# A change to a kernel

A Trainium2 kernel in raw Bass. Each change is traced through the code before it is run; then its result is given, and at the end why.

## The inputs

From the reference program:

~~~python
D_MODEL = 1024
BATCH = 1
SEQ = 512
DEPTH = 2
DEC_BATCH = 8
DEC_SEQ = 8
PAST_LEN = 4096
PAGE_SIZE = 128
N_A_LAYERS = DEPTH // 2
N_B_LAYERS = DEPTH - N_A_LAYERS
SSM_GROUP_WIDTH = 16
SSM_GROUPS = D_MODEL // SSM_GROUP_WIDTH
SSM_STATE = 64
SSM_CHUNK = 128
DT_MIN = 0.001
DT_MAX = 0.1
N_HEADS = 16
HEAD_DIM = 64
N_KV = 4
HEADS_PER_KV = N_HEADS // N_KV
N_BRANCH = 3
CMP_BLOCK = 32
CMP_STRIDE = 16
CMP_HIDDEN = 256
SEL_BLOCK = 64
N_SELECT = 16
WINDOW = 512
Q_BLOCK = 128
ATTN_SCALE = HEAD_DIM ** -0.5
FORCE_SCORE = 1e4
NEG_INF = -1e30
TINY = 1e-30
N_EXPERT_GROUPS = 4
EXPERTS_PER_GROUP = 8
N_EXPERTS = N_EXPERT_GROUPS * EXPERTS_PER_GROUP
TOP_K_IN_GROUP = 2
D_EXPERT = 256
MOE_ROW_BLOCK = 128
DEEPNORM_ALPHA = (2 * DEPTH) ** 0.25
DEEPNORM_BETA = (8 * DEPTH) ** -0.25
LN_EPS = 1e-5
kernel_name = 'yoco_s5_nsa_hmoe_step'
~~~

The reference program's inputs, by name, type and shape:

~~~text
x_prompt: float32 [1, 512, 1024]
x_sample: float32 [8, 8, 1024]
state_ssm: float32 [1, 8, 64, 64, 2]
cache_cmp_kv: float32 [320, 128, 2, 4, 64]
cache_slc_kv: float32 [320, 128, 2, 4, 64]
cache_win_kv: float32 [8, 512, 2, 4, 64]
page_table: int32 [8, 32]
a_w_in: float32 [1, 1024, 1024]
a_lambda_re: float32 [1, 64, 64]
a_lambda_im: float32 [1, 64, 64]
a_log_dt: float32 [1, 64]
a_b_re: float32 [1, 64, 64, 16]
a_b_im: float32 [1, 64, 64, 16]
a_c_re: float32 [1, 64, 16, 64]
a_c_im: float32 [1, 64, 16, 64]
a_d: float32 [1, 1024]
a_w_glu: float32 [1, 1024, 2048]
kv_w: float32 [1024, 1536]
cmp_pe: float32 [2, 32, 64]
cmp_w1: float32 [2, 2048, 256]
cmp_w2: float32 [2, 256, 64]
b_w_qg: float32 [1, 1024, 1072]
b_w_o: float32 [1, 1024, 1024]
moe_w_group: float32 [2, 1024, 4]
moe_w_expert: float32 [2, 1024, 32]
moe_w_gate_up: float32 [2, 32, 1024, 512]
moe_w_down: float32 [2, 32, 256, 1024]
ln_g: float32 [2, 2, 1024]
ln_b: float32 [2, 2, 1024]
~~~

## The kernel

This version passes the check below. Parts that the changes do not touch are left out, as marked.

~~~python
from contextlib import ExitStack
import numpy as np
import concourse.bass as bass
from concourse import mybir
F32 = mybir.dt.float32
F32R = mybir.dt.float32r
BF16 = mybir.dt.bfloat16
I32 = mybir.dt.int32
U32 = mybir.dt.uint32
ALU = mybir.AluOpType
ACT = mybir.ActivationFunctionType
AX = mybir.AxisListType.X
P = 128
D = 1024
KT = D // P
SEQ = 512
DEC_B, DEC_S = 8, 8
TOK = SEQ + DEC_B * DEC_S
TILES = [(0, 128), (128, 128), (256, 128), (384, 128), (512, 64)]
NT = len(TILES)
PAST, PAGE = 4096, 128
N_POOL = 320
SG, SP_, SW, CH = 64, 64, 16, 8
NCP = SEQ // CH
NC_ = NCP + DEC_B
NH, HD, NKV, HPK = 16, 64, 4, 4
# ... lines 27 to 33 left out
NG, EPG, NE, DE = 4, 8, 32, 256
RB = 64
# ... lines 36 to 39 left out
ALPHA = (2 * 2) ** 0.25
# ... lines 41 to 51 left out
    def __init__(self, eng, sem, base=0):
        self.eng, self.sem, self.n, self.count = eng, sem, base, 0
# ... lines 54 to 76 left out
    def sem(self, name):
        return Scope.handles(self.nc, [f"{self.name}_{name}"])[0]
# ... lines 79 to 81 left out
        def _(pool):
            nc.clear_and_free_semaphores(Scope.spent)
# ... lines 84 to 89 left out
            def _(pool):
                pool.memset(ident[:, :], 0.0).then_inc(zeroed, 1)
                pool.memset(jmat[:, :], 0.0).then_inc(zeroed, 1)
                pool.memset(eps[:, :], EPS).then_inc(zeroed, 1)
                pool.wait_ge(zeroed, 3)
                pool.affine_select(out=ident[:, :], in_=ident[:, :], compare_op=ALU.not_equal, fill=1.0,
                                   base=0, pattern=[[-1, P]], channel_multiplier=1).then_inc(made, 1)
                pool.affine_select(out=jmat[:, 0:64], in_=jmat[:, 0:64], compare_op=ALU.not_equal, fill=-1.0,
                                   base=-64, pattern=[[-1, 64]], channel_multiplier=1).then_inc(made, 1)
                pool.affine_select(out=jmat[:, 64:P], in_=jmat[:, 64:P], compare_op=ALU.not_equal, fill=1.0,
                                   base=0, pattern=[[-1, 64]], channel_multiplier=1).then_inc(made, 1)
                pool.wait_ge(made, 3)
# ... lines 102 to 123 left out
        self.n, self.full, self.used = n, full, used
    def claim(self, pe, job):
        old = job - self.n
        if old >= 0:
            pe.wait_ge(self.used[old % 2], old // 2 + 1)
        return job % self.n
    def done(self, ins):
        ins.then_inc(self.full, 1)
    def all_used(self, eng, jobs):
        if jobs > 0:
            eng.wait_ge(self.used[0], (jobs + 1) // 2)
        if jobs > 1:
            eng.wait_ge(self.used[1], jobs // 2)
# ... lines 137 to 139 left out
def s5(nc, A, R, ident, jmat, x, u_dram, h_out, glu_in, x_in):
    with Scope(nc, "s5") as s:
# ... lines 142 to 146 left out
        xT, uc = R(13568, KT, CH, NC_), R(13568, SG, NC_)
# ... lines 148 to 160 left out
        gT = R(GT_S5, KT, NC_, CH)
# ... lines 162 to 176 left out
        bank = s.banks()
# ... lines 178 to 191 left out
        Q = 8
        TURN_BACK = 2
        flat = "p g c -> p (g c)"
# ... lines 195 to 210 left out
        with nc.Block() as block:
# ... lines 212 to 249 left out
            def _(pool):
                pool.iota(cidx, pattern=[[1, NCP]], base=0, channel_multiplier=0,
                          allow_small_or_imprecise_dtypes=True).then_inc(cidx_made, 1)
                pool.wait_ge(full, NTURN)
                pool.memset(zero, 0.0).then_inc(zeroed, 1)
# ... lines 255 to 324 left out
            def _(v):
# ... lines 326 to 366 left out
                br, bi = (b_in[:, i, :].rearrange(pw, w=16) for i in range(2))
# ... lines 368 to 382 left out
                for i in range(4):
                    dst = x1 if i < 2 else y1
# ... lines 385 to 388 left out
                for i in range(4):
                    dst = x2 if i < 2 else y2
# ... lines 391 to 432 left out
                def back(q):
# ... lines 434 to 437 left out
                    src = bank[3 + n % 5][:, :].rearrange("p (g c) -> p g c", g=Q)
# ... lines 439 to 466 left out
            def _(pe):
                for job in range(NTURN):
# ... lines 469 to 471 left out
                    if job >= 4:
                        pe.wait_ge(used, job - 3)
# ... lines 474 to 476 left out
                    ins.then_inc(full, 1)
                def turn_table():
                    pe.wait_ge(t20_ready, 1)
                    for k in range(20):
                        ins = pe.transpose(bank[4 + k // 8][:, 64 * (k % 8):64 * (k % 8) + 64],
                                           t20[:, k, :, :].rearrange("g r p -> g (r p)"), ident[0:64, 0:64])
                        if k in (7, 15, 19):
                            ins.then_inc(turned, 1)
                def turn_bc(j):
# ... lines 486 to 490 left out
                    for w in range(8 * (j % 2), 8 * (j % 2) + 8):
                        src = (bb[:, :, :].rearrange("g r (p w) -> g (r p) w", w=16)[:, :, w] if which == 0 else
                               c_in[:, w, :, :].rearrange("g r p -> g (r p)"))
                        ins = pe.transpose(bank[4 + (3 + j) % 4][:, 64 * (w % 8):64 * (w % 8) + 64], src, ident[0:64, 0:64])
                    ins.then_inc(turned, 1)
                def cross(i):
                    pe.wait_ge(moved, 5 if i < 2 else 7)
                    src = (x1 if i < 2 else y1)[:, 32 * (i % 2):32 * (i % 2) + 32, :].rearrange("p g w -> p (g w)")
                    pe.matmul(bank[4 + (3 + i) % 4][:, :], jmat[:, :], src, start=True, stop=True).then_inc(jdone, 1)
                pe.wait_ge(wx_in, 16)
                pe.wait_ge(used, NTURN)
                xf = xT[:, :, :, :].rearrange("p k s c -> p k (s c)")
                for job in range(NTURN, NJOB):
                    m, h = (job - NTURN) // 2, (job - NTURN) % 2
                    pe.wait_ge(used, job - 3)
# ... lines 506 to 508 left out
                    ins.then_inc(full, 1)
# ... lines 510 to 525 left out
                pe.wait_ge(used, NJOB)
# ... lines 527 to 533 left out
                def chunk_states(j):
                    if j >= 3:
                        pe.wait_ge(v_moved, j - 2)
                    for n, g in enumerate(v_groups(j)):
                        ins = pe.matmul(bank[j % 3][:, NC_ * n:NC_ * n + NC_], et[:, g], uc[:, g, :], start=True, stop=True)
                    ins.then_inc(v_full, 1)
                def cross_scan(n):
# ... lines 541 to 543 left out
                    if kind == 0:
                        pe.wait_ge(v_moved, v_jobs_of(q))
                        src = v_[:, Q * q:Q * q + Q, 0:NCP]
                    elif kind == 1:
                        pe.wait_ge(gs_ready, q + 1)
                        src = gt[:, q, 0]
                    else:
                        src = hs.rearrange("p b g -> p (b g)")
                    pe.matmul(bank[3 + n % 5][:, :], jmat[:, :], src, start=True, stop=True).then_inc(j_full, 1)
# ... lines 553 to 556 left out
                for n, (kind, q) in enumerate(ISSUE):
# ... lines 558 to 591 left out
                turn_out(KT - 1)
ET_BANKS = (0, 1, 2, 3, 6, 7)
ISSUE = [p for n in range(10) for p in ([(0, n)] if n < 8 else []) + ([(1, n - 2)] if n >= 2 else [])] + [(2, 0)]
GT_S5 = ARENA - KT * TOK
X_OFF, XT_OFF, GB_OFF, FREE = 0, 5120, 9728, 11776
def glu(nc, A, R, x, w_in, x_in):
    with Scope(nc, "glu") as s:
        gT = R(GT_S5, KT, NC_, CH)
        w = glu_weights(R)
        sg = R(38720, 2, 512)
        fv = R(39744, 2, 512)
# ... lines 603 to 644 stand in the diff
        gb = R(GB_OFF, 2, D)
        st = R(FREE, NT, 2, 6)
        mv = R(FREE + 64, NT, 2)
        sd = R(FREE + 80, NT)
        rs = R(FREE + 88, NT)
        nm = R(FREE + 94, NT)
        bank = s.banks()
        gb_in, dve, stats, root, inv, normed, scaled, shifted, full, used, stored = (
            s.sem(n) for n in ("gb_in", "dve", "stats", "root", "inv", "normed", "scaled", "shifted", "full", "used", "stored"))
        with nc.Block() as block:
            @block.sync
            def _(sp):
# ... lines 657 to 663 left out
                for i, (t0, n) in enumerate(TILES):
                    sp.wait_ge(shifted, i + 1)
                    if x_dram is not None:
                        sp.dma_start(x_dram[t0:t0 + n, :], x[0:n, i, :]).then_inc(stored, 16)
                        n_st += 1
                    if outs is not None:
                        dst = outs[0][0, t0:t0 + n, :] if i < 4 else outs[1].rearrange("b t d -> (b t) d")
                        sp.dma_start(dst, x[0:n, i, :]).then_inc(stored, 16)
                        n_st += 1
                sp.wait_ge(stored, 16 * n_st)
            @block.vector
            def _(v):
                link = Link(v, dve)
                def measure(i):
                    n = TILES[i][1]
# ... lines 679 to 682 left out
                def invert(i):
                    n = TILES[i][1]
# ... lines 685 to 688 left out
                def scale(i):
                    n = TILES[i][1]
# ... lines 691 to 701 left out
            def _(pool):
                for i, (t0, n) in enumerate(TILES):
                    pool.wait_ge(scaled, i + 1)
                    pool.tensor_tensor(x[0:n, i, :], x[0:n, i, :], gb[0:n, 1, :], ALU.add).then_inc(shifted, 1)
            @block.tensor
            def _(pe):
                if not turn:
                    return
                for i, (t0, n) in enumerate(TILES):
                    pe.wait_ge(shifted, i + 1)
                    for h in range(2):
                        j = 2 * i + h
                        if j >= 8:
                            pe.wait_ge(used, j - 7)
                        for k in range(4):
                            ins = pe.transpose(bank[j % 8][:, P * k:P * k + n],
                                               x[0:n, i, P * (4 * h + k):P * (4 * h + k) + P], ident[0:n, 0:n])
                        ins.then_inc(full, 1)
            @block.scalar
            def _(act):
                def root_of(i):
                    n = TILES[i][1]
# ... lines 724 to 734 left out
                for i, (t0, n) in enumerate(TILES):
                    for h in range(2):
                        j = 2 * i + h
                        act.wait_ge(full, j + 1)
                        nc.scalar.copy(xT[:, 4 * h:4 * h + 4, t0:t0 + n],
                                       bank[j % 8][:, :].rearrange("p (k t) -> p k t", k=4)[:, :, 0:n]).then_inc(used, 1)
# ... lines 741 to 744 left out
DST_OFF = FREE + 96
WT_OFF = FREE + 112
# ... lines 747 to 751 left out
def route(nc, R, name, ident, weights, row_tok):
    with Scope(nc, name) as s:
        xT = R(XT_OFF, KT, TOK)
        rt, rt_more = R(RT_OFF, NPAIR, dt=I32), R(RT_MORE_OFF, NMORE, dt=I32, np_=RB)
        be, more = R(BE_OFF, NMORE, dt=I32), R(MORE_OFF, 1, dt=I32)
        dst, wt = R(DST_OFF, NT, 2, dt=I32), R(WT_OFF, 2, NT)
# ... lines 758 to 771 left out
        low, gsum, gw, dif, ed, inv = (place(NT) for _ in range(6))
# ... lines 773 to 783 left out
        bank = s.banks(4)
        lT_full, lT_moved = s.sem("lT_full"), s.sem("lT_moved")
        made, zeroed, cleared, logit, dve, lmoved, exp_in, exp_out, ohs, ranked, dests, scattered, rt_in = (
            s.sem(n) for n in ("made", "zeroed", "cleared", "logit", "dve", "lmoved", "exp_in", "exp_out", "ohs",
                               "ranked", "dests", "scattered", "rt_in"))
        with nc.Block() as block:
            @block.sync
            def _(sp):
                for j in range(1, RING):
                    weights.load_gate_up(sp, j, j)
                    weights.load_down(sp, j, j)
            @block.scalar
            def _(act):
                for j, (a, b) in enumerate(((0, SEQ), (SEQ, TOK))):
                    act.wait_ge(lT_full, j + 1)
                    nc.scalar.copy(lgT[:, a:b], bank[2 + j][0:NG + NE, 0:b - a]).then_inc(lT_moved, 1)
                act.wait_ge(zeroed, 1)
                act.dma_start(row_tok.rearrange("(p b) o -> p (b o)", p=RB), zero).then_inc(cleared, 16)
                act.wait_ge(exp_in, 1)
                nc.scalar.activation(ex, ex, ACT.Exp).then_inc(exp_out, 1)
                act.wait_ge(exp_in, 2)
                nc.scalar.activation(ed, dif, ACT.Exp).then_inc(exp_out, 1)
                act.wait_ge(scattered, 16 * 2 * NT)
                act.dma_start(rt, row_tok[0:NE * RB].rearrange("(b r) o -> r (b o)", r=P), allow_slow_non_contiguous=True).then_inc(rt_in, 16)
                act.dma_start(rt_more, row_tok[NE * RB:NROW].rearrange("(b r) o -> r (b o)", r=RB), allow_slow_non_contiguous=True).then_inc(rt_in, 16)
                act.wait_ge(rt_in, 32)
# ... lines 810 to 856 left out
            def _(v):
# ... lines 858 to 866 left out
                src = bank[0][:, 0:36 * NT].rearrange("p (i n) -> p i n", i=NT)
# ... lines 868 to 880 left out
                flat = "p i e -> p (i e)"
# ... lines 882 to 919 left out
class Weights:
# ... lines 921 to 927 left out
    def load_gate_up(self, sp, pair, q):
        for e in range(2):
            src = self.A["moe_w_gate_up"][self.layer, bass.ds(2 * pair + e, 1)].rearrange("o (p k) n -> p (o k) n", p=P)
            sp.dma_start(self.gate_up[q][e], src).then_inc(self.gate_up_in[q], 16)
    def load_down(self, sp, pair, q):
        for e in range(2):
            src = self.A["moe_w_down"][self.layer, bass.ds(2 * pair + e, 1)].rearrange("o (p k) n -> p (o k) n", p=P)
# ... lines 935 to 955 left out
        sg, h, hT = place(DE), place(DE), [place(2, P) for _ in range(2)]
        assert at[0] <= W_OFF
        bank = s.banks()
# ... lines 959 to 974 left out
            def _(sp):
                for j in range(RING, NPAIR):
                    sp.wait_ge(gu_done, j - RING + 1)
                    weights.load_gate_up(sp, j, j % RING)
                    sp.wait_ge(dn_done, j - RING + 1)
                    weights.load_down(sp, j, j % RING)
            @block.gpsimd
            def _(pool):
                def gather(i, q):
                    j = 2 * i + q
                    after(pool, x_turned, j - 1)
                    pool.tensor_copy(idx[q][:, 0:1], rt[:, j:j + 1]).then_inc(idx_ready, 1)
                    pool.wait_ge(idx_ready, j + 1)
                    pool.sem_inc(gather_go, 1)
                    pool.indirect_dma_start(out=xg[q], out_offset=None, in_=x_dram,
                                            in_offset=bass.IndirectOffsetOnAxis(ap=idx[q][:, 0:1], axis=0)).then_inc(x_in[q], 16)
                pairs(pool, gather)
# ... lines 992 to 1091 left out
        sg, h, hT, y = place(DE), place(DE), place(2, RB, np_=P), place(D)
        bank = s.banks()
# ... lines 1094 to 1108 left out
            def _(sp):
                def load(b, first):
                    e = sp.value_load(be[0:1, bass.ds(b, 1)], min_val=0, max_val=NE - 1)
                    if not first:
                        sp.wait_ge(dn_done, b)
                    sp.dma_start(weights.gate_up[0][0], A["moe_w_gate_up"][layer, bass.ds(e, 1)].rearrange("o (p k) n -> p (o k) n", p=P)).then_inc(w_in, 16)
                    sp.dma_start(weights.down[0][0], A["moe_w_down"][layer, bass.ds(e, 1)].rearrange("o (p k) n -> p (o k) n", p=P)).then_inc(w_in, 16)
                    sp.wait_ge(y_ready, 2 * b + 2)
                    sp.dma_start(y_rows[bass.ds(RB * (b + NE), RB), :], y).then_inc(y_out, 16)
                if_more(sp, lambda: sp.wait_ge(y_out, 16 * NMORE), load)
            @block.gpsimd
            def _(pool):
                def gather(b, first):
                    if not first:
                        pool.wait_ge(x_turned, b)
                    pool.tensor_copy(idx[:, 0:1], rt_more[:, bass.ds(b, 1)]).then_inc(idx_ready, 1)
                    pool.wait_ge(idx_ready, b + 1)
                    pool.sem_inc(gather_go, 1)
                    pool.indirect_dma_start(out=xg, out_offset=None, in_=x_dram,
                                            in_offset=bass.IndirectOffsetOnAxis(ap=idx[:, 0:1], axis=0)).then_inc(x_in, 16)
                if_more(pool, None, gather)
# ... lines 1130 to 1182 left out
            def _(act):
                def body(b, first):
                    act.wait_ge(gu_done, b + 1)
                    if not first:
                        act.wait_ge(h_ready, b)
                    nc.scalar.activation(sg, BG[0:RB, 0:DE], ACT.Silu).then_inc(sg_ready, 1)
                    act.wait_ge(h_turned, b + 1)
                    if not first:
                        act.wait_ge(dn_done, b)
                    nc.scalar.copy(hT.rearrange("p k t -> p (k t)"), BH[:, 0:2 * RB]).then_inc(hT_ready, 1)
                if_more(act, None, body)
def combine(nc, R, name, x, y_rows):
    with Scope(nc, name) as s:
        dst, wt = R(DST_OFF, NT, 2, dt=I32), R(WT_OFF, 2, NT)
# ... lines 1197 to 1201 left out
            def _(pool):
                for i, (t0, n) in enumerate(TILES):
                    for k in range(2):
                        pool.indirect_dma_start(out=yg[0:n, i, k, :], out_offset=None, in_=y_rows,
                                                in_offset=bass.IndirectOffsetOnAxis(ap=dst[0:n, i, k:k + 1], axis=0)).then_inc(y_in[i], 16)
                for i in range(NT):
                    pool.wait_ge(y_in[i], 32)
            @block.vector
            def _(v):
                link = Link(v, dve)
                for i, (t0, n) in enumerate(TILES):
                    v.wait_ge(y_in[i], 32)
                    link(v.tensor_scalar(yg[0:n, i, 0, :], yg[0:n, i, 0, :], wt[0:n, 0, i:i + 1], None, ALU.mult))
                    link(v.scalar_tensor_tensor(out=yg[0:n, i, 0, :], in0=yg[0:n, i, 1, :], scalar=wt[0:n, 1, i:i + 1],
                                                in1=yg[0:n, i, 0, :], op0=ALU.mult, op1=ALU.add))
                    link(v.scalar_tensor_tensor(out=x[0:n, i, :], in0=x[0:n, i, :], scalar=ALPHA, in1=yg[0:n, i, 0, :],
                                                op0=ALU.mult, op1=ALU.add))
HR = 4096
def compress_cache(nc, A, ident, idx_cmp, idx_slc, pe_bias, ck_dram, cv_dram, spare_rows):
    with Scope(nc, "cc") as s:
# ... lines 1222 to 1238 left out
        bank = s.banks()
# ... lines 1240 to 1246 left out
        stored = [s.sem(f"stored{i}") for i in range(2)]
        cache = A["cache_cmp_kv"].rearrange("n (i s) k g d -> (n i) (s k g d)", s=8)
        AHEAD = NR - 1
        with nc.Block() as block:
# ... lines 1251 to 1273 left out
            def _(sp):
                pt = A["page_table"]
                with nc.allow_non_contiguous_dma(reason="page numbers, four bytes each"):
                    for g in range(0, 16, 2):
                        src = pt.rearrange("b (h g) -> g (b h)", g=16)[g].partition_broadcast(8)
                        sp.dma_start(raw1[8 * g:8 * g + 8, :], src).then_inc(pages_in, 16)
                    sp.dma_start(w1[:, :, :], A["cmp_w1"].rearrange("k (t p) h -> p k t h", p=P)[:, 0]).then_inc(w_in[0], 16)
                    for g in range(4):
                        src = pt.rearrange("b (j g) -> g (b j)", g=4)[g].partition_broadcast(32)
# ... lines 1283 to 1390 left out
            def _(act):
# ... lines 1392 to 1396 left out
                def unit(u, kv, first=False, last=False, bias=False):
                    steps = next_steps(u, kv, last)
                    for sp_ in range(8):
                        nxt = steps(sp_)
                        if bias and sp_ == 7:
                            act.wait_ge(pb, kv + 1)
                            nc.scalar.copy(pe_bias[:, 2 * kv:2 * kv + 2], BO[:, 2 * kv:2 * kv + 2]).then_inc(pb_moved, 1)
# ... lines 1404 to 1415 left out
                with nc.allow_non_contiguous_dma(reason="page numbers, four bytes each"):
                    for g in range(1, 16, 2):
                        src = pt.rearrange("b (h g) -> g (b h)", g=16)[g].partition_broadcast(8)
                        act.dma_start(raw1[8 * g:8 * g + 8, :], src).then_inc(pages_in, 16)
# ... lines 1420 to 1431 left out
            def _(v):
# ... lines 1433 to 1437 left out
                def out(u, kv, gp, b, first=False):
                    v.wait_ge(out_done, 2 * u + gp + 1)
                    if gp == 0 and not first:
                        v.wait_ge(stored[kv], 16 * b)
# ... lines 1442 to 1503 left out
                def split_rest(quarter):
                    ts = slice(4 * quarter, 4 * quarter + 4)
# ... lines 1506 to 1531 left out
A_FREE = GT_OFF + NT * 48 + 16
def first_kv_weights(A, R, first_in):
    def load(sp):
        wkv = R(A_FREE, KT, 1536)
        sp.dma_start(wkv[:, :, 0:512], A["kv_w"].rearrange("(k p) n -> p k n", p=P)[:, :, 0:512]).then_inc(first_in, 16)
    return load
def projections(nc, A, R, outs, gate_dram, first_in):
    with Scope(nc, "proj") as s:
        xT = R(XT_OFF, KT, TOK)
        kv, q = R(KV_OFF, NT, 3, 512), R(Q_OFF, 8, TOK)
        gates = R(GT_OFF, NT, 48)
        wkv = R(A_FREE, KT, 1536)
        wq = R(A_FREE + KT * 1536, KT, NH * HD + 48)
        bank = s.banks()
        wq_in, full, stored, gates_done = (s.sem(n) for n in ("wq_in", "full", "stored", "gates_done"))
# ... lines 1547 to 1553 stand in the diff
        with nc.Block() as block:
            @block.sync
            def _(sp):
                for br in range(1, 3):
                    sp.dma_start(wkv[:, :, 512 * br:512 * br + 512],
                                 A["kv_w"].rearrange("(k p) n -> p k n", p=P)[:, :, 512 * br:512 * br + 512]).then_inc(wkv_in[br], 16)
                sp.dma_start(wq, A["b_w_qg"].rearrange("(k p) n -> p k n", p=P)).then_inc(wq_in, 16)
                for b in range(DEC_B):
# ... lines 1562 to 1595 stand in the diff
                        b = ring.claim(pe, NKVJ + 2 * m + h)
                        for k in range(KT):
                            ins = pe.matmul(bank[b][:, 0:half], wq[:, k, P * m:P * m + P], xT[:, k, half * h:half * h + half],
                                            start=(k == 0), stop=(k == KT - 1))
                        ring.done(ins)
                b = ring.claim(pe, NKVJ + 16)
                for i, (t0, n) in enumerate(TILES):
                    for k in range(KT):
                        ins = pe.matmul(bank[b][0:n, 48 * i:48 * i + 48], xT[:, k, t0:t0 + n], wq[:, k, NH * HD:],
                                        start=(k == 0), stop=(k == KT - 1))
# ... lines 1606 to 1614 stand in the diff
                    eng.wait_ge(full, j + 1)
                    scaled(q[:, m, half * h:half * h + half], bank[j % 8][:, 0:half]).then_inc(used[me], 1)
            @block.vector
            def _(v):
                empty(v, v.tensor_copy, lambda o, i: v.tensor_scalar(o, i, SCALE, None, ALU.mult), 0)
            @block.scalar
            def _(act):
                empty(act, nc.scalar.copy, lambda o, i: nc.scalar.mul(o, i, SCALE), 1)
                j = NKVJ + 16
                act.wait_ge(full, j + 1)
                for i, (t0, n) in enumerate(TILES):
                    nc.scalar.activation(gates[0:n, i, :], bank[j % 8][0:n, 48 * i:48 * i + 48], ACT.Sigmoid).then_inc(gates_done, 1)
def compress_prompt(nc, A, R, ident, pe_bias, rows, ckp, cvp):
    with Scope(nc, "cp") as s:
        NS = 32
        raw = R(A_FREE, 2 * HR, np_=NS)
# ... lines 1631 to 1634 left out
        bank = s.banks()
        raw_in, w_in, turned, moved_a, moved_v, mm_done, hid_ready, out_done, dve = (
            s.sem(n) for n in ("raw_in", "w_in", "turned", "moved_a", "moved_v", "mm_done", "hid_ready", "out_done", "dve"))
        with nc.Block() as block:
            @block.sync
            def _(sp):
                sp.dma_start(raw, rows[0].rearrange("(n s) k g d -> n (s k g d)", s=16)).then_inc(raw_in, 16)
                sp.dma_start(w1, A["cmp_w1"].rearrange("k (t p) h -> p k t h", p=P)).then_inc(w_in, 16)
                sp.dma_start(w2, A["cmp_w2"].rearrange("k (m p) d -> p k m d", p=P)).then_inc(w_in, 16)
            @block.tensor
            def _(pe):
                pe.wait_ge(raw_in, 16)
                for kv in range(2):
                    for q in range(2):
# ... lines 1649 to 1653 left out
                        ins.then_inc(turned, 1)
# ... lines 1655 to 1674 left out
            def move(eng, copy, sem_, g2):
                for kv in range(2):
                    for q in range(2):
                        eng.wait_ge(turned, 2 * kv + q + 1)
                        for st in range(8 * q, 8 * q + 8):
                            for gp in range(2):
                                c = 64 * (st % 8) + NS * gp
                                copy(xt[64 * (st % 2):64 * (st % 2) + 64, kv, st // 2, 2 * gp + g2, :],
                                     bank[2 * kv + q][64 * g2:64 * g2 + 64, c:c + NS]).then_inc(sem_, 1)
            @block.scalar
            def _(act):
                move(act, nc.scalar.copy, moved_a, 0)
                for kv in range(2):
                    for m in range(2):
                        act.wait_ge(mm_done, 2 * kv + m + 1)
                        nc.scalar.activation(hid[:, kv, m, :, 0:31], bank[4 + 2 * kv + m][:, 0:NKV * 31].rearrange("p (g c) -> p g c", g=NKV),
                                             ACT.Gelu_apprx_tanh, bias=pe_bias[:, 2 * kv + m:2 * kv + m + 1]).then_inc(hid_ready, 1)
            @block.vector
            def _(v):
                move(v, v.tensor_copy, moved_v, 1)
                v.wait_ge(out_done, 1)
                v.tensor_copy(ckp[:, :, 0:31], bank[0][:, 0:64].rearrange("p (q c) -> p q c", q=2)[:, :, 0:31]).then_inc(dve, 1)
                v.tensor_copy(cvp[0:31, :], bank[1][0:31, 0:256]).then_inc(dve, 1)
def attention_masks(nc, R, cm, cma, cm01, nmask, wmask, hsum, forced):
    with Scope(nc, "masks") as s:
# ... lines 1700 to 1703 left out
        made, dve = s.sem("made"), s.sem("dve")
# ... lines 1705 to 1740 left out
def prompt_attention(nc, A, R, ident, ckp, cvp, cm, cma, cm01, kt_s, oT):
    with Scope(nc, "pa") as s:
        kv, q = R(KV_OFF, NT, 3, 512), R(Q_OFF, 8, TOK)
# ... lines 1744 to 1758 left out
        psS = [s.ctx.enter_context(nc.psum_tensor(f"pa_s{i}", [P, 2, 512], F32)) for i in range(2)]
        psT = [s.ctx.enter_context(nc.psum_tensor(f"pa_t{i}", [P, 512], F32)) for i in range(2)]
        psO = [s.ctx.enter_context(nc.psum_tensor(f"pa_o{i}", [P, 512], F32)) for i in range(2)]
        dve, halves, k_turned, k_moved, c_full, c_exp_in, c_exp, c_scaled, c_turned, c_moved_a, c_moved_v = (
            s.sem(n) for n in ("dve", "halves", "k_turned", "k_moved", "c_full", "c_exp_in", "c_exp", "c_scaled", "c_turned", "c_moved_a", "c_moved_v"))
        s_full, max_ready, p_ready, scaled, pv_done, o_full, o_moved = (
            s.sem(n) for n in ("s_full", "max_ready", "p_ready", "scaled", "pv_done", "o_full", "o_moved"))
        t_full = [s.sem("t_full0"), s.sem("t_full1")]
        t_used = [s.sem("t_used0"), s.sem("t_used1")]
        units = [(i, gp, br, n) for i in range(4) for gp in range(2) for br in range(2) for n in range(4)]
        NU = len(units)
        with nc.Block() as block:
            @block.tensor
            def _(pe):
                for j in range(4):
                    br, gp = j // 2, j % 2
# ... lines 1775 to 1777 left out
                for j in range(4):
                    br, gp = j // 2, j % 2
# ... lines 1780 to 1809 left out
                def scores(u):
                    i, gp, br, n = units[u]
# ... lines 1812 to 1829 left out
                def outputs(grp):
                    i, gp, br, _ = units[4 * grp]
# ... lines 1832 to 1859 left out
            def turned_out(eng, copy, u, e):
                i, gp, br, n = units[u]
# ... lines 1862 to 1898 left out
            def _(v):
# ... lines 1900 to 1907 left out
                for i in range(4):
# ... lines 1909 to 1912 left out
                    src = psS[i % 2][:, :, 0:256].rearrange("p e (m c) -> p e m c", m=8)[:, :, :, 0:31]
# ... lines 1914 to 1950 left out
OT_OFF = ARENA - KT * TOK
# ... lines 1952 to 1957 left out
        zeroed, done, g_in = s.sem("zeroed"), s.sem("done"), s.sem("g_in")
        with nc.Block() as block:
            @block.gpsimd
            def _(pool):
                pool.memset(qbd, 0.0).then_inc(zeroed, 1)
            @block.vector
            def _(v):
                v.wait_ge(zeroed, 1)
                for g in range(NKV):
                    gp, g2 = g // 2, g % 2
                    r = slice(64 * g2, 64 * g2 + 64)
                    dst = qbd[r, :, gp, 32 * g:32 * g + 32].rearrange("p b (n l) -> p b n l", n=HPK)
                    src = q[r, 4 * gp:4 * gp + 4, SEQ:TOK].rearrange("p n (b l) -> p b n l", b=DEC_B)
                    v.tensor_copy(dst, src).then_inc(done, 1)
            @block.sync
            def _(sp):
                for b in range(DEC_B):
                    src = gate_dram.rearrange("(b l) (h r) -> b h l r", b=DEC_B, r=3)[b]
                    sp.dma_start(gs[:, b, :], src).then_inc(g_in, 16)
                sp.wait_ge(g_in, 16 * DEC_B)
def sample_attention(nc, A, R, ident, idx_slc, ck_dram, cv_dram, kt_s, nmask, wmask, hsum, forced, gs, oT):
    with Scope(nc, "sa") as s:
# ... lines 1980 to 1985 left out
        NJ = 8
# ... lines 1987 to 2002 left out
        bank = s.banks()
# ... lines 2004 to 2022 left out
        with nc.Block() as block:
# ... lines 2024 to 2039 left out
            def _(sp):
                def body(b, first):
                    def row(x):
                        return x[b:b + 1] if isinstance(b, int) else x[bass.ds(b, 1)]
                    if not first:
                        sp.wait_ge(c_full, b)
                    sp.dma_start(ck.rearrange("p a n -> p (a n)"), row(ck_dram).rearrange("o p n -> p (o n)")).then_inc(ck_in, 16)
                    if not first:
                        sp.wait_ge(v_done, NO * b)
                    sp.dma_start(cv.rearrange("p a n -> p (a n)"), row(cv_dram).rearrange("o p n -> p (o n)")).then_inc(cv_in, 16)
                    sp.dma_start(raw[NJ].rearrange("p s n -> p (s n)"),
                                 row(A["cache_win_kv"]).rearrange("o (p s) k g d -> p (o s k g d)", s=4)).then_inc(win_in, 16)
                samples(sp, body)
            @block.tensor
            def _(pe):
                def body(b, first):
# ... lines 2056 to 2092 left out
                    def turn_p(n):
# ... lines 2094 to 2104 left out
                        for r in range(4):
# ... lines 2106 to 2109 left out
                            src = pc[:, P * r:P * r + P] if q == 0 else \
# ... lines 2111 to 2145 left out
            def _(act):
                def body(b, first):
                    def move_k(j):
# ... lines 2149 to 2151 left out
                        nc.scalar.copy(turned_k(j)[:, 1, :], psK[1][:, :]).then_inc(k_moved_a, 1)
# ... lines 2153 to 2158 left out
                    def exp(j):
                        act.wait_ge(max_ready, 2 * b + 1 if j < NJ else 2 * b + 2)
# ... lines 2161 to 2164 left out
                    def move_p(n):
# ... lines 2166 to 2168 left out
                        if ORDER[n] == 0:
                            nc.scalar.copy(ptn[:, 0:256], psT[1][:, 0:256])
                            nc.scalar.copy(ptn[0:64, 256:512], psT[1][0:64, 256:512]).then_inc(t_moved_a, 1)
                        else:
                            nc.scalar.copy(pt[1], psT[1][:, :]).then_inc(t_moved_a, 1)
# ... lines 2174 to 2183 left out
            def _(v):
                NL = 24
                def body(b, first):
# ... lines 2187 to 2224 left out
                    for j in range(8):
# ... lines 2226 to 2232 left out
                        n = 512 + 64 * (j == NJ - 1)
# ... lines 2234 to 2257 left out
                    for br, src in ((0, O1[:, 0:256]), (1, O0[:, 0:256]), (2, O1[:, 256:512])):
                        for g in range(NKV):
                            r = slice(32 * g, 32 * g + 32)
                            x = src[r, HD * g:HD * g + HD]
                            if br == 0:
                                ins = v.tensor_scalar(ob[r, :], x, cf[r, 0:1], None, ALU.mult)
                            elif br == 1:
                                ins = v.scalar_tensor_tensor(out=ob[r, :], in0=x, scalar=cf[r, 1:2], in1=ob[r, :], op0=ALU.mult, op1=ALU.add)
                            else:
                                for e in range(2):
                                    dst = obs[r, 0, e, :] if first else obs[r, bass.ds(b, 1), e, :].rearrange("p o d -> p (o d)")
                                    ins = v.scalar_tensor_tensor(out=dst, in0=x, scalar=cf[r, 2:3], in1=ob[r, :], op0=ALU.mult, op1=ALU.add)
                        link(ins)
                    v.sem_inc(ob_ready, 1)
                    used = link.count
                    assert used == NL, used
                v.memset(pc[:, 255:256], 0.0).then_inc(pad_ready, 1)
                v.wait_ge(pad_ready, 1)
                samples(v, body)
                v.wait_ge(ob_turned, 1)
                for b in range(DEC_B):
                    for e in range(2):
# ... lines 2280 to 2289 stand in the diff
            def _(sp):
                sp.dma_start(w, A["b_w_o"][0].rearrange("(k p) n -> p k n", p=P)).then_inc(w_in, 16)
# ... lines 2292 to 2314 stand in the diff
def build(nc, A, O):
    def dram(name, shape, dt=F32):
        return nc.dram_tensor(name, shape, dt).ap()
    Scope.spent = []
    with Scope(nc, "all") as s:
        ident, jmat = s.sb("ident", [P, P]), s.sb("jmat", [P, P])
        A["eps"] = s.sb("eps", [P, 1])
        idx_cmp, idx_slc = s.sb("idx_cmp", [P, 4 * DEC_B], I32), s.sb("idx_slc", [P, 8 * DEC_B], I32)
        pe_bias, gates_s = s.sb("pe_bias", [P, 4]), s.sb("gates_s", [P, DEC_B, 3])
        ck_dram, cv_dram = dram("ck", [DEC_B, P, 512]), dram("cv", [DEC_B, P, 512])
        y_rows = dram("y_rows", [NROW, D])
# ... lines 2326 to 2328 left out
        R = Region(s.sb("arena", [P, ARENA]))
        x = R(X_OFF, NT, D)
        glu_in = Scope.handles(nc, [f"glu_weights{i}_in" for i in range(3)])
        x_in = Scope.handles(nc, ["glu_x_in"])[0]
        s5(nc, A, R, ident, jmat, x, dram("u", [D, TOK]), O["h_last"], glu_in, x_in)
        glu(nc, A, R, x, glu_in, x_in)
        recycle(nc)
        for layer in range(2):
# ... lines 2337 to 2339 left out
            x_dram, row_tok = dram(f"x{layer}", [TOK, D]), dram(f"row_tok{layer}", [NROW, 1], I32)
# ... lines 2341 to 2350 left out
def attention(nc, A, O, R, x, ident, idx_slc, pe_bias, gates_s, ck_dram, cv_dram, gate_dram, kv_in):
    at = [XT_OFF]
# ... lines 2353 to 2355 left out
    projections(nc, A, R, [O[n] for n in ("p_cmp", "p_slc", "p_win", "s_cmp", "s_slc", "s_win")], gate_dram, kv_in)
# ... lines 2357 to 2362 left out
    oT = R(OT_OFF, KT, TOK)
    prompt_attention(nc, A, R, ident, ck_p, cv_p, causal, seen, seen01, new_keys, oT)
    sample_queries(nc, R, gate_dram, gates_s)
    sample_attention(nc, A, R, ident, idx_slc, ck_dram, cv_dram, new_keys, new_mask, win_mask, head_sum, forced, gates_s, oT)
    attention_out(nc, A, R, x, oT)
def kernel(**inputs):
# ... lines 2369 to 2378 left out
    wq = w[:, :D].reshape(D, 2, 2, HPK, HD).transpose(0, 1, 3, 2, 4).reshape(D, D)
    given["b_w_qg"] = _np.concatenate([wq, w[:, D:]], axis=1)
    given["b_w_o"] = given["b_w_o"].reshape(1, 2, 2, HPK, HD, D).transpose(0, 1, 3, 2, 4, 5).reshape(1, D, D)
# ... lines 2382 to 2396 left out
~~~

## The check

Each version is built for the chip and then run in the instruction-level simulator with its race detector on. The run must end, and the outputs must be finite and agree with the reference within bounds. A version can fail by a data race, a semaphore race, a deadlock, NaN or inf, wrong values, a read of memory that it has not written, or a refusal by the build. The simulator fills memory that was never written with NaN and refuses most reads of bytes that still belong to an earlier tile.

## Change 1, to the kernel above

~~~diff
--- before.py
+++ after.py
@@ -603,42 +603,60 @@
         bank = s.banks()
         names = ("full", "sig", "used", "fused")
         full, sig, used, fused = (s.sem(n) for n in names)
-        jobs = [(i, h) for i in range(NT) for h in range(2)]
+        jobs = [(i, h) for i in range(4) for h in range(2)]
+        NJ = len(jobs)
         with nc.Block() as block:
             @block.vector
             def _(v):
                 v.wait_ge(x_in, 32)
                 for j, (i, h) in enumerate(jobs):
-                    n = TILES[i][1]
-                    xs = x[0:n, i, 512 * h:512 * h + 512]
+                    xs = x[:, i, 512 * h:512 * h + 512]
                     v.wait_ge(sig, j + 1)
-                    v.tensor_tensor(fv[0:n, j % 2], bank[(2 * j) % 8][0:n, :], sg[0:n, j % 2], ALU.mult).then_inc(used, 1)
+                    v.tensor_tensor(fv[:, j % 2], bank[(2 * j) % 8][:, :], sg[:, j % 2], ALU.mult).then_inc(used, 1)
                     v.wait_ge(used, j + 1)
-                    v.scalar_tensor_tensor(out=xs, in0=xs, scalar=ALPHA, in1=fv[0:n, j % 2],
+                    v.scalar_tensor_tensor(out=xs, in0=xs, scalar=ALPHA, in1=fv[:, j % 2],
+                                           op0=ALU.mult, op1=ALU.add).then_inc(fused, 1)
+                v.wait_ge(sig, NJ + 1)
+                for h in range(2):
+                    r = slice(64 * h, 64 * h + 64)
+                    v.tensor_tensor(fv[0:64, h], bank[(2 * NJ) % 8][r, :], sg[r, NJ % 2], ALU.mult).then_inc(used, 1)
+                for h in range(2):
+                    xs = x[0:64, 4, 512 * h:512 * h + 512]
+                    v.wait_ge(used, NJ + h + 1)
+                    v.scalar_tensor_tensor(out=xs, in0=xs, scalar=ALPHA, in1=fv[0:64, h],
                                            op0=ALU.mult, op1=ALU.add).then_inc(fused, 1)
             @block.scalar
             def _(act):
-                for j, (i, h) in enumerate(jobs):
-                    n = TILES[i][1]
+                for j in range(NJ + 1):
                     act.wait_ge(full, j + 1)
                     if j >= 2:
                         act.wait_ge(used, j - 1)
-                    nc.scalar.activation(sg[0:n, j % 2], bank[(2 * j + 1) % 8][0:n, :], ACT.Sigmoid).then_inc(sig, 1)
+                    nc.scalar.activation(sg[:, j % 2], bank[(2 * j + 1) % 8][:, :], ACT.Sigmoid).then_inc(sig, 1)
             @block.tensor
             def _(pe):
+                def turned(k):
+                    return gT[:, k].rearrange("p c s -> p (c s)")
                 for j, (i, h) in enumerate(jobs):
-                    t0, n = TILES[i]
+                    t0 = TILES[i][0]
                     if j >= 4:
                         pe.wait_ge(used, j - 3)
                     for part in range(2):
                         for k in range(KT):
                             if j == 0 and part == 0 and k in (0, 4, 6):
                                 pe.wait_ge(w_in[(0, 4, 6).index(k)], 16)
-                            ins = pe.matmul(bank[(2 * j + part) % 8][0:n, :],
-                                            gT[:, k].rearrange("p c s -> p (c s)")[:, t0:t0 + n],
+                            ins = pe.matmul(bank[(2 * j + part) % 8][:, :], turned(k)[:, t0:t0 + P],
                                             w[k][:, D * part + 512 * h:D * part + 512 * h + 512],
                                             start=(k == 0), stop=(k == KT - 1))
                     ins.then_inc(full, 1)
+                pe.wait_ge(used, NJ - 3)
+                t0 = TILES[4][0]
+                for part in range(2):
+                    for k in range(KT):
+                        for h in range(2):
+                            ins = pe.matmul(bank[(2 * NJ + part) % 8][64 * h:64 * h + 64, :], turned(k)[:, t0:t0 + 64],
+                                            w[k][:, D * part + 512 * h:D * part + 512 * h + 512],
+                                            start=(k == 0), stop=(k == KT - 1))
+                ins.then_inc(full, 1)
 def layer_norm(nc, A, R, name, layer, which, ident, x, outs=None, x_dram=None, turn=True, weights=None, next_in=None):
     with Scope(nc, name) as s:
         xT = R(XT_OFF, KT, TOK)
@@ -1547,7 +1565,9 @@
         wkv_in = [first_in, s.sem("wkv_in1"), s.sem("wkv_in2")]
         used = (s.sem("used_v"), s.sem("used_a"))
         ring = Split(8, full, used)
-        NKVJ = 3 * NT
+        KVJ = [(0, i) for i in range(4)] + [(1, i) for i in range(4)] + [(0, 4)] + [(2, i) for i in range(5)]
+        PAIR = KVJ.index((0, 4))
+        NKVJ = len(KVJ)
         half = TOK // 2
         p_out, s_out = outs[0:3], outs[3:6]
         n_out = [0]
@@ -1562,34 +1582,35 @@
                     sp.dma_start(s_out[2][b, 0:504].rearrange("t k g d -> t (k g d)"),
                                  A["cache_win_kv"][b, 8:512].rearrange("t k g d -> t (k g d)")).then_inc(stored, 16)
                 n = DEC_B
-                for br in range(3):
-                    for i in range(NT):
-                        ring.all_used(sp, NT * br + i + 1)
-                        flat = "t k g d -> t (k g d)"
-                        if i < 4:
-                            dst = p_out[br][0, P * i:P * i + P].rearrange(flat)
-                            sp.dma_start(dst, kv[:, i, br, :]).then_inc(stored, 16)
+                flat = "t k g d -> t (k g d)"
+                for j, (br, i) in enumerate(KVJ):
+                    ring.all_used(sp, j + 1)
+                    if i < 4:
+                        sp.dma_start(p_out[br][0, P * i:P * i + P].rearrange(flat), kv[:, i, br, :]).then_inc(stored, 16)
+                        n += 1
+                    elif br == 0:
+                        for e in range(2):
+                            sp.dma_start(s_out[e].rearrange("b t k g d -> (b t) (k g d)"), kv[0:64, i, e, :]).then_inc(stored, 16)
                             n += 1
-                        elif br < 2:
-                            sp.dma_start(s_out[br].rearrange("b t k g d -> (b t) (k g d)"), kv[0:64, i, br, :]).then_inc(stored, 16)
+                    else:
+                        for b in range(DEC_B):
+                            sp.dma_start(s_out[2][b, 504:512].rearrange(flat), kv[8 * b:8 * b + 8, i, br, :]).then_inc(stored, 16)
                             n += 1
-                        else:
-                            for b in range(DEC_B):
-                                sp.dma_start(s_out[2][b, 504:512].rearrange(flat), kv[8 * b:8 * b + 8, i, br, :]).then_inc(stored, 16)
-                                n += 1
                 sp.wait_ge(gates_done, NT)
                 sp.dma_start(gate_dram, gates[0:64, 4, :]).then_inc(stored, 16)
                 sp.wait_ge(stored, 16 * (n + 1))
             @block.tensor
             def _(pe):
-                for br in range(3):
-                    pe.wait_ge(wkv_in[br], 16)
-                    for i, (t0, n) in enumerate(TILES):
-                        b = ring.claim(pe, NT * br + i)
-                        for k in range(KT):
-                            ins = pe.matmul(bank[b][0:n, :], xT[:, k, t0:t0 + n], wkv[:, k, 512 * br:512 * br + 512],
+                for j, (br, i) in enumerate(KVJ):
+                    t0, n = TILES[i]
+                    if i == 0:
+                        pe.wait_ge(wkv_in[br], 16)
+                    b = ring.claim(pe, j)
+                    for k in range(KT):
+                        for e in range(2 if j == PAIR else 1):
+                            ins = pe.matmul(bank[b][n * e:n * e + n, :], xT[:, k, t0:t0 + n], wkv[:, k, 512 * (br + e):512 * (br + e) + 512],
                                             start=(k == 0), stop=(k == KT - 1))
-                        ring.done(ins)
+                    ring.done(ins)
                 pe.wait_ge(wq_in, 16)
                 for m in range(8):
                     for h in range(2):
@@ -1606,9 +1627,11 @@
                 ring.done(ins)
             def empty(eng, copy, scaled, me):
                 for j in range(me, NKVJ, 2):
-                    br, i = j // NT, j % NT
+                    br, i = KVJ[j]
                     n = TILES[i][1]
                     eng.wait_ge(full, j + 1)
+                    if j == PAIR:
+                        copy(kv[0:n, i, 1, :], bank[j % 8][n:2 * n, :])
                     copy(kv[0:n, i, br, :], bank[j % 8][0:n, :]).then_inc(used[me], 1)
                 for j in range(NKVJ + (NKVJ + me) % 2, NKVJ + 16, 2):
                     m, h = (j - NKVJ) // 2, (j - NKVJ) % 2
@@ -2280,10 +2303,12 @@
                         r = slice(64 * e, 64 * e + 64)
                         src = (O0, O1)[b // 4][r, P * (b % 4):P * (b % 4) + P].rearrange("p (a e n l) -> p a e n l", a=2, e=2, n=HPK)[:, :, e, :, :]
                         v.tensor_copy(oT[r, :, SEQ + 8 * b:SEQ + 8 * b + 8].rearrange("p (a n) l -> p a n l", a=2), src)
+SCRATCH_OFF = XT_OFF
 def attention_out(nc, A, R, x, oT):
     with Scope(nc, "ao") as s:
         w = R(A_FREE, KT, D)
         bank = s.banks()
+        low, lowered = R(SCRATCH_OFF, 512, np_=64), s.sem("lowered")
         w_in, full, used = s.sem("w_in"), s.sem("full"), s.sem("used")
         with nc.Block() as block:
             @block.sync
@@ -2292,23 +2317,33 @@
             @block.tensor
             def _(pe):
                 pe.wait_ge(w_in, 16)
-                for i, (t0, n) in enumerate(TILES):
+                for j in range(8):
+                    t0, h = TILES[j // 2][0], j % 2
+                    for k in range(KT):
+                        ins = pe.matmul(bank[j][:, :], oT[:, k, t0:t0 + P], w[:, k, 512 * h:512 * h + 512], start=(k == 0), stop=(k == KT - 1))
+                    ins.then_inc(full, 1)
+                t0 = TILES[4][0]
+                pe.wait_ge(used, 1)
+                for k in range(KT):
                     for h in range(2):
-                        j = 2 * i + h
-                        if j >= 8:
-                            pe.wait_ge(used, j - 7)
-                        for k in range(KT):
-                            ins = pe.matmul(bank[j % 8][0:n, :], oT[:, k, t0:t0 + n], w[:, k, 512 * h:512 * h + 512],
-                                            start=(k == 0), stop=(k == KT - 1))
-                        ins.then_inc(full, 1)
+                        ins = pe.matmul(bank[0][64 * h:64 * h + 64, :], oT[:, k, t0:t0 + 64], w[:, k, 512 * h:512 * h + 512],
+                                        start=(k == 0), stop=(k == KT - 1))
+                ins.then_inc(full, 1)
+            @block.scalar
+            def _(act):
+                act.wait_ge(full, 9)
+                nc.scalar.copy(low, bank[0][64:P, :]).then_inc(lowered, 1)
             @block.vector
             def _(v):
-                for i, (t0, n) in enumerate(TILES):
-                    for h in range(2):
-                        j = 2 * i + h
-                        v.wait_ge(full, j + 1)
-                        xs = x[0:n, i, 512 * h:512 * h + 512]
-                        v.scalar_tensor_tensor(out=xs, in0=xs, scalar=ALPHA, in1=bank[j % 8][0:n, :], op0=ALU.mult, op1=ALU.add).then_inc(used, 1)
+                for j in range(10):
+                    i, h = j // 2, j % 2
+                    n = TILES[i][1]
+                    v.wait_ge(full, min(j, 8) + 1)
+                    if j == 9:
+                        v.wait_ge(lowered, 1)
+                    xs = x[0:n, i, 512 * h:512 * h + 512]
+                    src = low if j == 9 else bank[j % 8][0:n, :]
+                    v.scalar_tensor_tensor(out=xs, in0=xs, scalar=ALPHA, in1=src, op0=ALU.mult, op1=ALU.add).then_inc(used, 1)
 OUTS = {"y_prompt": [1, SEQ, D], "y_sample": [DEC_B, DEC_S, D], "h_last": [P, DEC_B + 1, SG],
         "p_cmp": [1, SEQ, 2, NKV, HD], "p_slc": [1, SEQ, 2, NKV, HD], "p_win": [1, SEQ, 2, NKV, HD],
         "s_cmp": [DEC_B, DEC_S, 2, NKV, HD], "s_slc": [DEC_B, DEC_S, 2, NKV, HD], "s_win": [DEC_B, SEQ, 2, NKV, HD]}
~~~

### Trace

1. Hunks in order.
   - `glu`: `jobs` shrinks to 8 with `NJ = 8`. The 64-row tile becomes one packed job on banks 0 and 1, with half h on partitions 64h..64h+63. It touches `sg`, `fv`, `x`, `full`, `sig`, `used`, `fused`.
   - `projections` setup: `KVJ`, `PAIR`, `NKVJ`.
   - `projections` sync: stores follow `KVJ`.
   - `projections` tensor: the pair job writes both halves of one bank.
   - `empty`: one extra copy for `PAIR`.
   - `attention_out`: new `low` at `SCRATCH_OFF`, new semaphore `lowered`, a scalar program, 9 PE jobs and 10 vector ops.

2. `glu`, PE. Jobs 0..3 use banks 0/1, 2/3, 4/5, 6/7. Job 4 waits `used` 1 and job 7 waits `used` 4. The packed job waits `used, NJ - 3` = 5 and writes banks 16%8 = 0 and 17%8 = 1. Their previous user is job 4. Its `tensor_tensor` raises `used` to 5 after waiting `sig` 5, so the sigmoid's read of bank 1 and the product's read of bank 0 are both finished.

3. Do the two interleaved groups in one bank spoil each other? Order is k outer, h inner: h=0 starts on partitions 0..63, then h=1 starts on 64..127. The Trainium skill's PSUM page says a first matmul clears written-bits over the bank times the quadrants it writes, and that groups in different quadrants are independent. The h=1 start clears quadrants 2 and 3 only, so the h=0 partial sum survives. M is 64 and the output starts at 64, a legal column tile. K is the full 128 rows for both, so no two row tiles share the bank.

4. `glu`, scalar. j runs 0..8. At j=8 it waits `full` 9 and `used` 7, then writes all of `sg[:, 0]` from bank 1. Slot 0 was last read by product 6, which made `used` 7. All 128 partitions of bank 1 were written by the two halves. `full` reaches 8+1 = 9, matching.

5. `glu`, vector tail. It waits `sig` 9. Product h reads `bank[0][r]` and `sg[r, 0]` with r starting at 0 or 64, and writes `fv[0:64, h]`. One input is PSUM and one SBUF, so the two-PSUM-input limit is met. Is output at partition 0 from inputs at 64 legal? `compress_prompt` already copies `bank[...][64 * g2:...]` to `xt[64 * (st % 2):...]` with unequal starts on both engines, which shows such a shift for copies. The product's two inputs share start 64. The sum waits `used` 9, then 10, each the matching product's increment. `x[0:64, 4, 512h:]` takes half h, the same columns of `w` that half h used. The values agree.

6. Can product h=1 overwrite `fv[:, 1]` while the sum of job 7 is still reading it? No semaphore wait covers that sum. It is an earlier instruction in the same VectorE queue, which is strict FIFO. One product stands between them, and by the vector page's model product h=1 is held: its input quadrant is 2 after a read at quadrant 0, so it starts only once every earlier Vector instruction is finished. For `fv[:, 0]`, the sum of job 6 precedes product 7, whose completion was waited as `used` 8. The hazard is write-after-read only; every read-after-write has a wait. This closes on the chip, with some residue about how strict the detector is.

7. `projections`, the list. `KVJ` is (0,0..3), (1,0..3), (0,4), (2,0..4): 4+4+1+5 = 14, and `PAIR` = 8. PE waits at i==0 occur at j=0, 4, 9. Job 8 reads branches 0 and 1 of `wkv`, whose waits passed at j=0 and j=4. Its bank is 0 and `claim` waits `used[0]` 1, from job 0. The outputs are `bank[0][0:64]` and `[64:128]`, separate quadrants as in step 3. For other jobs e=0 gives rows 0:n as before.

8. Parity. `empty` takes j = 0,2,..12 on vector and 1,3,..13 on scalar. The q range starts at 14+(14+0)%2 = 14 for vector and 14+(14+1)%2 = 15 for scalar, so parity holds through 29. The gate job was 31 and is now 30, an even job emptied by scalar: does that break the split? PE claims bank 6 and waits `used[0]` 22//2+1 = 12; even jobs 0..22 number 12, all emptied by vector. Scalar waits `full` 31, and PE has 14+16+1 = 31 `done` calls. No later claim counts job 30 in `used[0]`, so nothing starves.

9. Pair copy. Vector handles j=8. It copies `bank[0][64:128]` to `kv[0:64, 4, 1]` with no increment, then `bank[0][0:64]` to `kv[0:64, 4, 0]` with `used[0]` becoming 5. Does the second's increment cover the first? The queue is strict FIFO, and the unchanged `ptn` copies in `sample_attention` publish a pair through the last one only. PE reuses bank 0 at job 16 after `used[0]` 5. Sync at j=8 calls `all_used(9)`: `used[0]` 5 and `used[1]` 4, right for both stores.

10. Stores counted: 8 cache copies, 12 prompt tiles, 2 for the pair, 8 for branch 2, total n = 30. The final wait is 16*31, including the gates. Job (0,4) falls in `elif br == 0`, (2,4) in `else`; (1,4) does not exist and its slot is stored by e=1.

11. `attention_out`, PE. Jobs 0..7 fill banks 0..7 once. The packed job waits `used` 1, which vector op 0 raises after reading bank 0. Then `full` becomes 9.

12. Scalar waits `full` 9 and reads `bank[0][64:P]`, while vector op 8 waits `full` 9 and reads `bank[0][0:64]`. Is that a bank collision? The PSUM page says collisions are per bank and quadrant, and different quadrants ran clean. The same split exists in `compress_prompt`, where `move` sends scalar to partitions 0..63 and vector to 64..127 of one bank on the same `turned` value. Closed.

13. Op 9 waits `lowered` 1, reads `low` (half 1) and writes `x[0:64, 4, 512:1024]`. Both SBUF inputs start at partition 0. Op 8 takes half 0. No cycle: scalar depends only on PE, and of the vector ops PE waits only for op 0.

14. `low` occupies words 5120..5631. `x` ends at 5*1024 = 5120, `w` starts at `A_FREE`, and `oT` ends the arena. Attention scratch placed from `XT_OFF` is not an operand of `attention_out`, and the printed call order puts this function last. Its left-out placements and any prefetch cannot be seen, though none is passed in here. Scalar writes all 64x512 before op 9. One more semaphore is taken; the total cannot be formed.

15. Weighing: no fault follows from the printed lines. The riskiest new access is the simultaneous read of the halves of bank 0 in `attention_out`, closed by the partition slices `[64:P]` and `[0:n]` with n=64 in different quadrants. Next is the `fv[:, 1]` rewrite, resting on VectorE order. The forecast is that the version should pass.

Verdict before the run: it passes the check (chance of passing: 82 in 100).

### Result

The version failed with a data race.

~~~text
RaceCondition: Single-core race (core 0)
WRITE(all_arena) without proper synchronization with prior op READ(all_arena) which is DVE instruction #862, but this WRITE is only synchronized with DVE instructions through #861.
Prior Instruction I-4965 : DVE TensorScalarPtr wait:S[glu_used]>=8 out=[dt.float32@all_arena_set+3584:[[52800, 128], [1, 512]]] in=[dt.float32@all_arena_set+3584:[[52800, 128], [1, 512]], 1.4142135623730951, dt.float32@all_arena_set+40256:[[52800, 128], [1, 512]]] op0=AluOpType.mult reverse0=False op1=AluOpType.add reverse1=False apply_transpose=False is_tensor_scalar_addr=False is_scalar_tensor_tensor=True is_tensor_tensor_scan=False negate_second_output=False  update:S[glu_fused]++1
Current Instruction I-4968 : DVE TensorTensor out=[dt.float32@all_arena_set+40256:[[52800, 64], [1, 512]]] in=[dt.float32@glu_bank0_set+32768:[[512, 64], [1, 512]], dt.float32@all_arena_set+3417920:[[52800, 64], [1, 512]]] op=AluOpType.mult  update:S[glu_used]++1
~~~

## Why change 1 failed

Another version passed the same check. Against the failing version:

~~~diff
--- before.py
+++ after.py
@@ -617,6 +617,7 @@
                     v.scalar_tensor_tensor(out=xs, in0=xs, scalar=ALPHA, in1=fv[:, j % 2],
                                            op0=ALU.mult, op1=ALU.add).then_inc(fused, 1)
                 v.wait_ge(sig, NJ + 1)
+                v.wait_ge(fused, NJ)
                 for h in range(2):
                     r = slice(64 * h, 64 * h + 64)
                     v.tensor_tensor(fv[0:64, h], bank[(2 * NJ) % 8][r, :], sg[r, NJ % 2], ALU.mult).then_inc(used, 1)
~~~

The message names job 7's sum (I-4965, DVE #862) and the tail's second product (I-4968). The sum reads `fv[:, 1]`, offset 39744+512 = 40256. The product `v.tensor_tensor(fv[0:64, h], ...)` with h=1 overwrites it.

Before the product, Vector has waited only on `used` 8, raised by job 7's product, and on `sig` 9. The detector therefore counts DVE completions through #861, one short. h=0 is safe: `fv[:, 0]` was last read by job 6's sum, older than #861. The deciding rule comes from the message: on DVE, queue order alone is not synchronization; a wait or an explicit drain must reach the reader's completion or a later DVE instruction's.

The old loop alternated product, wait, sum. Product 9 came after `used` 9, raised by product 8, which follows sum 7. Splitting the tail into two loops moved that wait behind both products.

The added `v.wait_ge(fused, NJ)` needs 8, which sum 7 raises. It genuinely orders the pair.

On a chip, the Vector page's hold model covers this product: its PSUM input starts in quadrant 2 after one in quadrant 0, so it starts only when earlier Vector instructions have finished. By that model only the checker objects; not run on a chip. The message and that page differ here.

The trace in hindsight. Step 6 found the exact pair and said "No semaphore wait covers that sum", then closed it with "strict FIFO" and the hold model, leaving "some residue about how strict the detector is". It assumed that a write-after-read within one engine needs no wait. FIFO describes the order of the queue, and the forecast was about the race detector.

The printed code gave the warning. The old loop, which ran over all ten jobs, placed `v.wait_ge(used, j + 1)` between each product and the next, so `used` 9 stood before product 9. The new first `for h in range(2)` has no wait inside. Counting what Vector had observed, `used` 8, against sum 7 behind it would have shown the gap. Step 6 used that very count correctly for `fv[:, 0]`.

Step 15 then ranked the `attention_out` bank read above this place. The counts in steps 2, 4 and 7 to 10 hold on recount. Step 9 also cites FIFO, but there a later copy's increment is actually waited on; the passing version keeps it.

To carry over. When a product/wait/sum loop is split so that the products run back to back, recount for each reused buffer the latest instruction whose completion the engine has waited for, and require it to reach the last reader even on the same engine. A hardware hold that makes the pair safe does not satisfy this race detector.
